# A change to a kernel

A Trainium2 kernel in raw Bass. Each change is traced through the code before it is run; then its result is given, and at the end why.

## The inputs

From the reference program:

~~~python
D_MODEL = 1024
BATCH = 1
SEQ = 256
DEPTH = 1
DEC_BATCH = 8
DEC_SEQ = 8
PAST_LEN = 2048
PAGE_SIZE = 128
SSD_INNER = 2 * D_MODEL
SSD_HEAD_DIM = 64
SSD_HEADS = SSD_INNER // SSD_HEAD_DIM
SSD_STATE = 128
SSD_GROUPS = 4
SSD_HPG = SSD_HEADS // SSD_GROUPS
CONV_K = 4
CONV_DIM = SSD_INNER + 2 * SSD_GROUPS * SSD_STATE
SSD_CHUNK = 128
GLA_HEADS = 4
GLA_KEY_DIM = D_MODEL // 2
GLA_VAL_DIM = D_MODEL
GLA_DK = GLA_KEY_DIM // GLA_HEADS
GLA_DV = GLA_VAL_DIM // GLA_HEADS
GLA_GATE_RANK = 16
GLA_TAU = 16.0
GLA_CHUNK = 64
N_EXPERTS = 16
N_EXPERT_GROUPS = 4
EXPERTS_PER_GROUP = N_EXPERTS // N_EXPERT_GROUPS
TOP_K = 2
EXPERT_FF = D_MODEL // 2
EPS = 1e-6
IN_SIZES = (SSD_INNER, CONV_DIM, SSD_HEADS, GLA_KEY_DIM, GLA_KEY_DIM, GLA_VAL_DIM, GLA_VAL_DIM,
            GLA_GATE_RANK, D_MODEL, D_MODEL)
IN_DIM = sum(IN_SIZES)
IN_OFFSETS = tuple(int(o) for o in np.cumsum(IN_SIZES)[:-1])
kernel_name = "hybrid_ssd_gla_moe_adaln_step"
~~~

The reference program's inputs, by name, type and shape:

~~~text
x_prompt: float32 [1, 256, 1024]
x_sample: float32 [8, 8, 1024]
c_prompt: float32 [1, 1024]
c_sample: float32 [8, 1024]
state_conv: float32 [1, 8, 3, 3072]
state_ssm: float32 [1, 8, 32, 64, 128]
state_gla: float32 [1, 8, 4, 128, 256]
w_ada: float32 [1, 1024, 6144]
b_ada: float32 [1, 6144]
norm1_w: float32 [1, 1024]
w_in: float32 [1, 1024, 10288]
conv_w: float32 [1, 4, 3072]
conv_b: float32 [1, 3072]
dt_bias: float32 [1, 32]
a_log: float32 [1, 32]
d_skip: float32 [1, 32]
ssd_norm_w: float32 [1, 2048]
w_ssd_br: float32 [1, 2048, 1024]
gla_gate_up: float32 [1, 16, 512]
gla_gate_b: float32 [1, 512]
gla_norm_w: float32 [1, 256]
w_gla_br: float32 [1, 1024, 1024]
merge_b: float32 [1, 2048]
w_out: float32 [1, 1024, 1024]
norm2_w: float32 [1, 1024]
w_router: float32 [1024, 16]
router_bias: float32 [16]
w_exp_gate: float32 [1, 16, 1024, 512]
w_exp_up: float32 [1, 16, 1024, 512]
w_exp_down: float32 [1, 16, 512, 1024]
final_norm_w: float32 [1024]
~~~

## The kernel

This version passes the check below. Parts that the changes do not touch are left out, as marked.

~~~python
from contextlib import ExitStack
import numpy as np
import concourse.bass as bass
from concourse import mybir
ALU = mybir.AluOpType
ACT = mybir.ActivationFunctionType
AX = mybir.AxisListType
F32 = mybir.dt.float32
U8 = mybir.dt.uint8
P = 128
D = 1024
KT = D // P
NP_, NS, ST = 256, 8, 8
NSAMP = NS * ST
T = NP_ + NSAMP
NSEQ = 1 + NS
HEADS, HD, NSTATE, GROUPS = 32, 64, 128, 4
PAIRS = HEADS // 2
PPG = PAIRS // GROUPS
GH, GDK, GDV = 4, 128, 256
# ... lines 21 to 30 left out
TAU = 16.0
R = 6
# ... lines 33 to 40 left out
V_ADA, V_N1, V_N2, V_FIN, V_CB, V_SSDN, V_MRG = 0, 48, 56, 64, 72, 96, 112
V_CW, V_GB, V_GN, V_DS = 128, 224, 228, 230
NV = V_DS + PAIRS
C_ID, C_U, C_R, C_ONE, C_CM, C_DM, C_RS, C_US, C_RSS, C_SEQ, C_PR = 0, 128, 256, 384, 512, 832, 1152, 1472, 1536, 1600, 1608
# ... lines 45 to 67 left out
C_GB = C_P3 + 12
C_GLA = C_GB + 4
# ... lines 70 to 78 left out
LEAD = R - 2
def build(nc, d):
    ctx = ExitStack()
    with ctx:
        def sb(name, shape, dt=F32):
            return ctx.enter_context(nc.sbuf_tensor(name, shape, dt))
        def sem(name):
            return ctx.enter_context(nc.semaphore(name))
# ... lines 87 to 90 left out
        vec = sb("vec", [P, NV])
        hF = sb("hF", [P, KT, T])
# ... lines 93 to 97 left out
        oF = sb("oF", [P, KT, T])
        rF = sb("rF", [P, KT, T])
# ... lines 100 to 102 left out
        mod = sb("mod", [P, 48, NSEQ])
        modA = sb("modA", [P, KT, NSEQ])
        scF = sb("scF", [P, KT, NSEQ])
        rst = sb("rst", [P, T])
# ... lines 107 to 119 left out
            def take(self, *dims, part=P):
                n = int(np.prod(dims))
                a = self.region[0:part, self.at:self.at + n]
                self.at += n
                assert self.at <= self.width, (self.at, self.width)
                if len(dims) == 2:
                    a = a.rearrange("p (a b) -> p a b", a=dims[0])
                if len(dims) == 3:
                    a = a.rearrange("p (a b c) -> p a b c", a=dims[0], b=dims[1])
                return a
# ... lines 130 to 156 left out
        eb = ssd.take(192)
# ... lines 158 to 161 left out
        prc = Carve(pre, 32 * 9 + 128 + 256 + 2 * T + 256)
        dtx = prc.take(3, HEADS)
        dta = prc.take(3, HEADS)
        csT = prc.take(3, HEADS)
        wdec = prc.take(4, HEADS)
# ... lines 167 to 173 stand in the diff
        gbF = moe.take(KT, T)
        rs4 = moe.take(GROUPS, T)
        sgt = moe.take(4, T)
# ... lines 177 to 214 left out
        x2 = zF[:, 0:KT, :]
        osq = regA[:, 0:KT * T].rearrange("p (k t) -> p k t", t=T)
        rsg = gF
# ... lines 218 to 221 left out
        ident = cst[:, C_ID:C_ID + P]
        upper = cst[:, C_U:C_U + P]
        after = cst[:, C_R:C_R + P]
        ones = cst[:, C_ONE:C_ONE + P]
# ... lines 226 to 234 left out
        TT = [(0, P, P), (P, 2 * P, P), (NP_, T, NSAMP)]
        s_first = sem("s_first")
        s_used = sem("s_used")
        s_ready = [sem(f"s_ready{i}") for i in range(R)]
# ... lines 239 to 244 left out
        s_nsq = sem("s_nsq")
        s_nss = sem("s_nss")
        s_nvar = sem("s_nvar")
# ... lines 248 to 253 stand in the diff
        s_gate = sem("s_gate")
        s_gxv = sem("s_gxv")
# ... lines 256 to 287 left out
        s_csa = sem("s_csa")
        s_btr = sem("s_btr")
        s_btc = sem("s_btc")
        s_cb = sem("s_cb")
        s_cbc = sem("s_cbc")
# ... lines 293 to 299 stand in the diff
        s_L = sem("s_L")
        s_Lx = sem("s_Lx")
# ... lines 302 to 317 left out
        s_osd = sem("s_osd")
        s_sil = sem("s_sil")
# ... lines 320 to 325 left out
        s_mxv = sem("s_mxv")
# ... lines 327 to 370 left out
        def expert_chunk(eng, e, j):
            eng.wait_ge(s_ready[expert_slot(j)], 16 * e + 16 * ((C_MOE + j) // R + 1))
# ... lines 373 to 375 left out
        class Chain:
# ... lines 377 to 381 left out
            def wait(self):
                self.eng.wait_ge(self.s, self.n)
# ... lines 384 to 396 left out
        def tile_done(eng, g):
            i, half = tile_chunk(g)
            eng.wait_ge(s_used if half else s_first, i + 1)
        @block.sync
        def _(sp):
            def load(i):
                if i >= R:
                    sp.wait_ge(s_used, i - R + 1)
                sp.dma_start(ring[:, i % R, :], d["w"][i]).then_inc(s_ready[i % R], 16)
# ... lines 406 to 451 left out
            nxt = C_P3 + LEAD
            for q in range(PAIRS):
                while nxt <= C_P3 + 3 * q // 4 + R - 1 and nxt < C_MOE:
                    load(nxt)
                    nxt += 1
# ... lines 457 to 463 stand in the diff
            sp.dma_start(x2, d["x"]).then_inc(s_x, 16)
            for i in range(nxt, C_MOE + R):
                load(i)
            def next_expert(e, j):
                sp.wait_ge(s_used, 6 * e + (C_MOE + j + 1))
                sp.dma_start(ring[:, expert_slot(j), :], d["w"][6 * e + (C_MOE + R + j)]).then_inc(
# ... lines 470 to 497 left out
            sp.dma_start(d["y"], hF[:, :, :]).then_inc(s_out, 16)
# ... lines 499 to 505 left out
        def _(pe):
            def chunk(i):
                pe.wait_ge(s_ready[i % R], 16 * (i // R + 1))
                return w8(i)
            def proj(g, rhs=None):
                i, half = tile_chunk(g)
# ... lines 512 to 514 left out
                for k in range(KT):
                    mm = pe.matmul(pj[g % 2][:, 0:T], w[:, k, half * P:half * P + P], hF[:, k, :],
                                   start=(k == 0), stop=(k == KT - 1))
                mm.then_inc(s_used if half else s_first, 1)
# ... lines 519 to 525 left out
            def ada_turn(c, out):
                pe.wait_ge(s_adc, c + 1)
                for half in range(2):
                    mm = pe.transpose(out[:, half * NSEQ:(half + 1) * NSEQ], adaS[:, c % 2, half * P:half * P + P],
# ... lines 530 to 539 stand in the diff
                    if c >= 2:
                        pe.wait_ge(s_adc, c - 1)
                    ada(c, b[2 + c % 2])
                if c:
                    pe.wait_ge(s_ld0, 16 * 3)
# ... lines 545 to 551 stand in the diff
            mm.then_inc(s_glr, 1)
            proj(0)
            pe.wait_ge(s_glrc, 1)
# ... lines 555 to 597 left out
            def gla_o(hd):
# ... lines 599 to 606 left out
                for v in range(2):
# ... lines 608 to 613 left out
                    for s in range(NS):
                        mm = pe.matmul(o[:, NP_ + ST * s:NP_ + ST * s + ST], sgi[:, s, v * P:v * P + P],
                                       qg[:, ST * s:ST * s + ST], start=False, stop=True,
                                       skip_group_check=True)
# ... lines 618 to 639 left out
            def sums():
# ... lines 641 to 654 left out
                pe.matmul(b[2][0:HEADS, NP_:T], dta[0:NSAMP, 2, :], upper_s, start=True, stop=True).then_inc(s_cs, 1)
# ... lines 656 to 675 left out
            for s in range(N2):
                if True:
# ... lines 678 to 705 left out
                        sums()
                    if 24 <= s < 27:
# ... lines 708 to 722 stand in the diff
                            mm.then_inc(s_oss, 1)
            ada_turn(23, b[5][:, 256:256 + 2 * NSEQ])
            for q in range(PAIRS):
# ... lines 726 to 728 left out
                if q:
                    pe.wait_ge(s_xdt, 2 * q)
# ... lines 731 to 747 stand in the diff
                              start=True, stop=True).then_inc(s_csb, 1)
                before, afterwards = p3_tiles(q)
# ... lines 750 to 764 left out
                pe.wait_ge(s_sin[q % 2], 16 * (q // 2 + 1))
                for s in range(NS):
# ... lines 767 to 772 stand in the diff
                pe.wait_ge(s_bm, g + 1)
                for half in range(2):
                    bank = b[5] if half == 0 else b[3]
                    if half == 0:
# ... lines 777 to 784 left out
                    for s in range(4):
                        mm = pe.matmul(bank[:, s * P:s * P + P], bm[0:NSAMP, 4 * half + s, :], xd[0:NSAMP, 3, :],
# ... lines 787 to 801 left out
            def tile(w, half, src, k0, first, last):
                for k in range(KT):
                    mm = pe.matmul(pj[half][:, 0:T], w[:, k, half * P:half * P + P], src[:, k0 + k, :],
                                   start=(first and k == 0), stop=(last and k == KT - 1), skip_group_check=True)
                mm.then_inc(s_used if half else s_first, 1)
            pe.wait_ge(s_ev, 80)
            pe.wait_ge(s_onv, 14)
            for c in range(4):
                w = chunk(C_GLA + c)
                for half in range(2):
                    if c:
                        pe.wait_ge(s_mxv, 2 * c + half - 1)
                    tile(w, half, oF, 0, True, True)
            pe.wait_ge(s_ynv, 21)
            for c in range(4):
                for h in range(2):
                    w = chunk(C_SSD + 2 * c + h)
                    for half in range(2):
# ... lines 820 to 825 stand in the diff
                for half in range(2):
# ... lines 827 to 834 stand in the diff
                                   start=(k == 0), stop=(k == KT - 1))
            mm.then_inc(s_rtp, 1)
            for t, (c0, c1, rows) in enumerate(TT):
                for half in range(2):
                    n = 2 * t + half
                    if n >= 4:
                        pe.wait_ge(s_htc, n - 3)
                    for k in range(4):
                        mm = pe.transpose(b[2 + n % 4][0:rows, k * P:k * P + P], hF[:, 4 * half + k, c0:c1], ident)
                    mm.then_inc(s_ht, 1)
            pe.wait_ge(s_rtv, ROUTER_OS)
            for t, rows in enumerate((P, P, NSAMP)):
                for u in range(t):
                    pe.matmul(b[1][:, 64 + t * E:64 + t * E + E], ones, os_[:, u, :], start=(u == 0), stop=False)
# ... lines 849 to 953 left out
        def seqs(a):
            return a[:, NP_:T].rearrange("p (s t) -> p s t", t=ST)
        @block.scalar
        def _(act):
            act.dma_start(scF[:, :, :], d["c"]).then_inc(s_ldc, 16)
            for dst, src in ((oF[:, :, :], "x"), (cst[:, :], "cst"), (vec[:, :], "vec")):
                act.dma_start(dst, d[src]).then_inc(s_ld0, 16)
            for dst, src in ((wgl[:, :, :], d["wgl"]), (gup[:, :], d["gup"]), (lvw[:, :], d["lvm"]),
# ... lines 962 to 965 left out
                act.dma_start(dst, src).then_inc(s_ld1, 16)
            act.wait_ge(s_ldc, 16)
            act.activation(scF[:, :, :], scF[:, :, :], ACT.Silu).then_inc(s_silc, 1)
# ... lines 969 to 974 stand in the diff
                    act.wait_ge(s_adt, c - 1)
                act.activation(adaS[:, c % 2, :], src[0:NSEQ, 0:256], ACT.Copy).then_inc(s_adc, 1)
            for c in range(8):
# ... lines 978 to 983 stand in the diff
            act.activation(glr[:, :], b[1][0:RANK, 0:T], ACT.Copy).then_inc(s_glrc, 1)
            def evac(g):
                tile_done(act, g)
                src = pj[g % 2][:, 0:T]
                if g < 4:
                    act.activation(qF[:, g, :], src, ACT.Copy, scale=float(GDK) ** -0.5).then_inc(s_ev, 1)
                elif g < 8:
                    act.activation(kF[:, g - 4, :], src, ACT.Copy).then_inc(s_ev, 1)
                elif g < 16:
                    if g >= 10:
                        act.wait_ge(s_vtr, g - 9)
                    act.activation(vst[:, g % 2, :], src, ACT.Copy).then_inc(s_ev, 1)
                elif g < 24:
                    act.activation(rF[:, g - 16, :], src, ACT.Copy).then_inc(s_ev, 1)
                elif g < 48:
# ... lines 999 to 1004 left out
                    act.activation(row[:, S0:EXTW].rearrange("p (s t) -> p s t", t=SW)[:, :, 3:SW], seqs(src),
                                   ACT.Copy).then_inc(s_ev, 1)
                elif g < 64:
# ... lines 1008 to 1012 left out
                    act.activation(zF[:, g - 48, :], src, ACT.Copy).then_inc(s_ev, 1)
                elif g < 72:
                    if g == 64:
                        act.wait_ge(s_onv, 14)
                    act.activation(rF[:, g - 64, :], src, ACT.Copy).then_inc(s_ev, 1)
                else:
                    t = g - 72
                    act.activation(gbF[:, t, :], src, ACT.Sigmoid,
                                   bias=vec[:, V_MRG + 8 + t:V_MRG + 9 + t]).then_inc(s_ev, 1)
# ... lines 1022 to 1025 left out
            act.activation(gax, gax, ACT.Exp, scale=-1.0).then_inc(s_gxa, 1)
            act.wait_ge(s_gxa, 2)
            act.activation(gax, gax, ACT.Ln, bias=1.0).then_inc(s_gxa, 1)
            for g in range(1, 16):
                evac(g)
            for s in range(N2):
                for j in (2 * s, 2 * s + 1):
                    if j < NL * GH and j % NL:
                        hd, lv, size, n = level_of(j)
                        act.wait_ge(s_ge, 8 * hd + lv)
                        act.activation(ebuf[:, j % 2, 0:n], ebuf[:, j % 2, 0:n], ACT.Exp,
                                       scale=1.0 / TAU).then_inc(s_gexp, 1)
                if s in F_SLOT:
                    hd = F_SLOT.index(s)
                    act.wait_ge(s_kde, hd + 1)
                    act.activation(ekd, ekd, ACT.Exp, scale=1.0 / TAU).then_inc(s_kdx, 1)
# ... lines 1042 to 1044 left out
                    act.activation(eg, gF[:, hd, NP_:T], ACT.Exp, scale=1.0 / TAU).then_inc(s_kdx, 1)
# ... lines 1046 to 1048 left out
                for hd in range(GH):
                    if s == F_SLOT[hd] + 2:
                        act.wait_ge(s_o, hd + 1)
                        for v in range(2):
                            act.activation(oF[:, 2 * hd + v, :], b[2 + v][:, 0:T], ACT.Copy).then_inc(s_oc, 1)
                    if s == F_SLOT[hd] + 4:
# ... lines 1055 to 1057 left out
                        act.activation(gfin, b[4][:, 0:GDV], ACT.Copy).then_inc(s_gpfc, 1)
# ... lines 1059 to 1063 left out
                if s == 21:
# ... lines 1065 to 1067 left out
                    act.activation(dta, dta, ACT.Exp, scale=-1.0).then_inc(s_dta, 1)
                    act.wait_ge(s_dta, 3)
                    act.activation(dta, dta, ACT.Ln, bias=1.0).then_inc(s_dta, 1)
                if s == 23:
                    act.activation(rF[:, :, :], rF[:, :, :], ACT.Silu).then_inc(s_sil, 1)
                    act.wait_ge(s_cs, 1)
                    act.wait_ge(s_dtv, 6)
                    act.activation(wdec[:, 0:3, :], b[1][:, 96:192].rearrange("p (a b) -> p a b", a=3),
                                   ACT.Exp).then_inc(s_csa, 1)
                    act.activation(wdec[0:NSAMP, 3, :], b[1][0:NSAMP, 192:224], ACT.Exp).then_inc(s_csa, 1)
# ... lines 1078 to 1107 stand in the diff
                act.wait_ge(s_pf, q + 1)
                if q >= 2:
                    act.wait_ge(s_pf_out[q % 2], 16 * (q // 2))
                act.activation(fin2[:, q % 2, :], b[2][:, T:T + P], ACT.Copy).then_inc(s_pfc, 1)
                for t in afterwards:
                    evac(48 + t)
            for g in range(GROUPS):
                act.activation(zF[:, 4 * g:4 * g + 4, :], zF[:, 4 * g:4 * g + 4, :], ACT.Silu).then_inc(s_sil, 1)
# ... lines 1116 to 1119 left out
            for t in range(8):
                evac(72 + t)
                if t < GROUPS:
                    act.wait_ge(s_ysm, t + 1)
                    act.activation(zF[:, 4 * t:4 * t + 4, :], xsF[:, 4 * t:4 * t + 4, :], ACT.Square).then_inc(s_ysq, 1)
            act.wait_ge(s_ynv, 4)
            act.activation(rs4, rs4, ACT.Sqrt).then_inc(s_ysd, 1)
# ... lines 1127 to 1133 stand in the diff
                           ACT.Sigmoid).then_inc(s_rta, 1)
            act.activation(scr[0:NSAMP, 2, :], b[1][0:NSAMP, 2 * E:3 * E], ACT.Sigmoid).then_inc(s_rta, 1)
            for n in range(6):
                t, half = divmod(n, 2)
                rows = TT[t][2]
                act.wait_ge(s_ht, n + 1)
                act.activation(hT[0:rows, t, half * 512:half * 512 + 512], b[2 + n % 4][0:rows, :],
                               ACT.Copy).then_inc(s_htc, 1)
            with act.If(few(act)):
                def first_half(e, v):
                    act.wait_ge(s_xt2, e + 1)
                    act.activation(heF[:, v, 0:4, :], b[0][:, 0:4 * CAP].rearrange("p (k c) -> p k c", k=4),
                                   ACT.Copy).then_inc(s_hea, 1)
                first_half(0, 0)
                def two(i, first, last):
                    for v in range(2):
# ... lines 1150 to 1159 left out
                        act.activation(yE[0:CAP, v, 0:512], pj[0][0:CAP, :], ACT.Copy).then_inc(s_eya, 1)
                expert_pairs(act, two)
                for n in range(6):
                    t, half = divmod(n, 2)
                    c0, c1, rows = TT[t]
                    act.wait_ge(s_yt, n + 1)
                    act.activation(yacc[:, 4 * half:4 * half + 4, c0:c1],
                                   b[n % 2][:, :].rearrange("p (k c) -> p k c", k=4)[:, :, 0:rows],
                                   ACT.Copy).then_inc(s_ytc, 1)
            with act.Else():
                act.wait_ge(s_ctr, 1)
                act.activation(combF[0:E, :], b[2][0:E, 0:T], ACT.Copy).then_inc(s_ctc, 1)
                for e in range(E):
                    act.wait_ge(s_cbb, e + 1)
                    act.activation(combB[:, e, :], b[4 + e % 2][:, 0:T], ACT.Copy).then_inc(s_cbx, 1)
# ... lines 1175 to 1188 left out
        def _(pool):
# ... lines 1190 to 1193 left out
            for s in range(N2 + 1):
# ... lines 1195 to 1207 left out
                if s in F_SLOT:
# ... lines 1209 to 1215 left out
                    pool.tensor_tensor(qg, qF[:, hd, NP_:T], eg, ALU.mult).then_inc(s_kdm, 1)
# ... lines 1217 to 1231 left out
                if s == 22:
                    pool.wait_ge(s_dtv, 4)
                    pool.tensor_tensor(dtm[0:NSAMP], dta[0:NSAMP, 2:3, :].to_broadcast([NSAMP, NS, HEADS]),
                                       seqm.unsqueeze(2).to_broadcast([NSAMP, NS, HEADS]), ALU.mult).then_inc(s_dtm, 1)
            for q in range(PAIRS):
                g = q // PPG
                if q % PPG == 0:
                    if q:
                        pool.wait_ge(s_sn, 2 * q)
                    else:
# ... lines 1242 to 1245 left out
                            pool.wait_ge(s_sgo[i], 16 * 8)
                        pool.wait_ge(s_pst, 16 * GH)
# ... lines 1248 to 1254 stand in the diff
                o_ = xdd[:, q % 2]
                hs = slice(2 * q, 2 * q + 2)
# ... lines 1257 to 1261 left out
                pool.tensor_tensor(byhead(o_[:, 0:2]), byhead(x_[:, 0:2]),
                                   wdec[:, 0:2, hs].unsqueeze(3).to_broadcast([P, 2, 2, HD]), ALU.mult).then_inc(s_xdd, 1)
                pool.tensor_tensor(byhead(o_[:, 2:3]), byhead(x_[:, 0:1]),
                                   wdec[:, 2:3, hs].unsqueeze(3).to_broadcast([P, 1, 2, HD]), ALU.mult).then_inc(s_xdd, 1)
                pool.tensor_tensor(byhead(o_[0:NSAMP, 3:4]), byhead(x_[0:NSAMP, 2:3]),
                                   wdec[0:NSAMP, 3:4, hs].unsqueeze(3).to_broadcast([NSAMP, 1, 2, HD]),
# ... lines 1268 to 1271 left out
                pool.tensor_tensor(byhead(so[:, q % 2]), byhead(sn[:, q % 2]),
                                   EB[:, :, hs].unsqueeze(3).to_broadcast([P, NS, 2, HD]), ALU.mult).then_inc(s_sm, 1)
# ... lines 1274 to 1297 left out
        def masked_cb(dve, g):
            dve.wait_ge(s_cb, g + 1)
            o_ = cbm[:, g % 2, :]
            if g == 0:
                for i in range(2):
                    dve.memset(cbm[64:P, i, NP_:T], 0.0)
            dve.tensor_tensor(o_[:, 0:NP_], b[3][:, 0:NP_], cmask[:, 0:NP_], ALU.mult).then_inc(s_cbc, 1)
            dve.tensor_tensor(o_[0:NSAMP, NP_:T], b[3][0:NSAMP, NP_:T], cmask[0:NSAMP, NP_:T], ALU.mult).then_inc(s_cbc, 1)
            dve.tensor_copy(o_[:, T:T + P], b[3][:, T:T + P]).then_inc(s_cbc, 1)
        @block.vector
        def _(dve):
            nv = Chain(dve, s_nv)
            st = Chain(dve, s_set)
# ... lines 1311 to 1343 stand in the diff
                                  ALU.add).then_inc(s_gxv, 1)
            dve.wait_ge(s_gxv, 4)
# ... lines 1346 to 1348 left out
            for hd in range(GH):
                dve.tensor_tensor_scan(gF[:, hd, :], reset, gx[:, hd, :], 0.0, ALU.mult, ALU.add).then_inc(s_gxv, 1)
# ... lines 1351 to 1388 left out
            def new_states(hd, bp):
# ... lines 1390 to 1395 left out
                for j in range(2):
                    s = 2 * bp + j
                    dve.scalar_tensor_tensor(sgo[:, bp % 2, j, :], sgi[:, s, :], eg[:, ST * s + ST - 1:ST * s + ST],
                                             b[4][:, j * GDV:(j + 1) * GDV], ALU.mult, ALU.add).then_inc(s_gsa, 1)
            def conv(ct):
# ... lines 1401 to 1408 left out
                if ct == 0:
                    st.wait()
                else:
                    cv.wait()
                cv(dve.tensor_scalar(cvo[:, 0:n], row[:, 0:n], w[0], vec[:, V_CB + c:V_CB + c + 1],
                                     ALU.mult, ALU.add))
                for i in (1, 2):
                    cv.wait()
                    cv(dve.scalar_tensor_tensor(cvo[:, 0:n], row[:, i:i + n], w[i], cvo[:, 0:n], ALU.mult, ALU.add))
                cv.wait()
# ... lines 1419 to 1422 left out
            on = Chain(dve, s_onv)
            for s in range(N2 + 1):
# ... lines 1425 to 1444 left out
                for hd in range(GH):
                    if s == F_SLOT[hd] + 1:
# ... lines 1447 to 1451 left out
                        dve.tensor_tensor(kdm[0:NSAMP], b[4][0:NSAMP, 2 * P:3 * P].unsqueeze(1).to_broadcast([NSAMP, NS, P]),
                                          seqm.unsqueeze(2).to_broadcast([NSAMP, NS, P]), ALU.mult).then_inc(s_kdc, 1)
# ... lines 1454 to 1457 left out
                if s == 21:
                    dve.wait_ge(s_dtp, 1)
                    dve.tensor_tensor(dtx[:, 0:2, :], b[0][:, 0:64].rearrange("p (a b) -> p a b", a=2),
                                      dtb[:, :].unsqueeze(1).to_broadcast([P, 2, HEADS]), ALU.add).then_inc(s_dtv, 1)
                    dve.tensor_tensor(dtx[0:NSAMP, 2, :], b[0][0:NSAMP, 64:96], dtb[0:NSAMP, :], ALU.add).then_inc(s_dtv, 1)
                if s == 22:
                    dve.wait_ge(s_dtv, 2)
                    dve.wait_ge(s_dta, 4)
                    dve.scalar_tensor_tensor(dtx, dtx, 0.0, dta, ALU.max, ALU.add).then_inc(s_dtv, 1)
                    dve.wait_ge(s_dtv, 3)
                    dve.scalar_tensor_tensor(dta, dtx, -1.0, aex[:, :].unsqueeze(1).to_broadcast([P, 3, HEADS]),
# ... lines 1469 to 1473 left out
                if s == 24:
                    dve.wait_ge(s_oc, 2 * GH)
                    dve.wait_ge(s_kdm, 2 * GH)
                    dve.tensor_tensor(osq, oF[:, :, :], oF[:, :, :], ALU.mult).then_inc(s_osq, 1)
                    dve.wait_ge(s_gpf, GH)
# ... lines 1479 to 1509 stand in the diff
                hs = slice(2 * q, 2 * q + 2)
                dve.wait_ge(s_xt, q + 1)
# ... lines 1512 to 1517 left out
                dve.tensor_tensor(x_[:, 0:2].rearrange("p a (h c) -> p a h c", h=2),
                                  b[0][:, 0:2 * P].rearrange("p (a h c) -> p a h c", a=2, h=2),
                                  dtx[:, 0:2, hs].unsqueeze(3).to_broadcast([P, 2, 2, HD]), ALU.mult).then_inc(s_xdt, 1)
                dve.tensor_tensor(x_[0:NSAMP, 2].rearrange("p (h c) -> p h c", h=2),
                                  b[0][0:NSAMP, 2 * P:3 * P].rearrange("p (h c) -> p h c", h=2),
                                  dtx[0:NSAMP, 2, hs].unsqueeze(2).to_broadcast([NSAMP, 2, HD]), ALU.mult).then_inc(s_xdt, 1)
                for j in range(2):
# ... lines 1525 to 1528 left out
                    for t, (c0, c1, rows) in enumerate(TT):
                        dve.tensor_scalar(L[0:rows, j, c0:c1], b[1 + j][0:rows, c0:c1], csT[0:rows, t, h:h + 1], 0.0,
                                          ALU.subtract, ALU.min).then_inc(s_L, 1)
                for j in range(2):
                    h = 2 * q + j
                    dve.wait_ge(s_Lx, h + 1)
                    dve.wait_ge(s_cbc, 3 * g + 3)
# ... lines 1536 to 1542 stand in the diff
                                            ALU.mult, ALU.add))
                yv(dve.tensor_tensor(t2, b[4][:, T:512], eb, ALU.mult))
                yv.wait()
                yv(dve.tensor_tensor(xsF[:, q, P:T], xsF[:, q, P:T], t2, ALU.add))
                dve.wait_ge(s_sm, q + 1)
                for half in range(2):
                    dve.wait_ge(s_sn, 2 * q + half + 1)
                    bank = b[5] if half == 0 else b[3]
                    o_ = so[:, q % 2, 4 * half:4 * half + 4]
                    dve.tensor_tensor(o_, o_, bank[:, :].rearrange("p (a b) -> p a b", a=4), ALU.add).then_inc(s_sa, 1)
# ... lines 1553 to 1555 left out
            for g in range(GROUPS):
                dve.wait_ge(s_sil, 2 + g)
# ... lines 1558 to 1568 left out
            yn.wait()
            for t in range(NX):
                y_ = xsF[:, t, :]
                yn(dve.scalar_tensor_tensor(y_, y_, vec[:, V_SSDN + t:V_SSDN + t + 1], rs4[:, t // 4, :],
                                            ALU.mult, ALU.mult))
            dve.wait_ge(s_ev, 80)
            mv = Chain(dve, s_mxv)
            for t in range(8):
                dve.wait_ge(s_used if t % 2 else s_first, C_GLA + t // 2 + 1)
                mv(dve.tensor_tensor(gbF[:, t, :], gbF[:, t, :], pj[t % 2][:, 0:T], ALU.mult))
            for t in range(8):
                dve.wait_ge(s_used if t % 2 else s_first, C_SSD + 2 * (t // 2) + 2)
                dve.wait_ge(s_sil, 6 + t)
                mv(dve.tensor_tensor(rF[:, t, :], rF[:, t, :], pj[t % 2][:, 0:T], ALU.mult))
                mv.wait()
# ... lines 1584 to 1589 stand in the diff
                                               ALU.mult, ALU.add))
                chain(dve.tensor_tensor(seqs(tmp), seqs(src), mod[:, base + t, 1:].unsqueeze(2).to_broadcast([P, NS, ST]),
                                        ALU.mult))
                chain.wait()
                chain(dve.tensor_tensor(seqs(x_), seqs(x_), seqs(tmp), ALU.add))
            for t in range(8):
                dve.wait_ge(s_used if t % 2 else s_first, C_OUT + t // 2 + 1)
# ... lines 1597 to 1605 stand in the diff
                rt.wait()
            def first_largest(out, val, w, prio, tmp):
                step(dve.tensor_reduce(mx, val, AX.X, ALU.max))
                step(dve.tensor_tensor(tmp, val, mx.to_broadcast([P, 3, w]), ALU.is_equal))
                step(dve.tensor_tensor(tmp, tmp, prio.unsqueeze(1).to_broadcast([P, 3, w]), ALU.mult))
                step(dve.tensor_reduce(mx2, tmp, AX.X, ALU.max))
                step(dve.tensor_tensor(out, tmp, mx2.to_broadcast([P, 3, w]), ALU.is_equal))
# ... lines 1613 to 1616 left out
            st.wait()
            step(dve.tensor_tensor(bie, scr, rb[:, :].unsqueeze(1).to_broadcast([P, 3, E]), ALU.add))
            step(dve.tensor_tensor(pair[:, :, 0:3], bi[:, :, 0:3], bi[:, :, 1:4], ALU.add))
            step(dve.tensor_tensor(pair[:, :, 3:5], bi[:, :, 0:2], bi[:, :, 2:4], ALU.add))
# ... lines 1621 to 1637 left out
            def dstep(ins):
                ds_(ins)
                ds_.wait()
# ... lines 1641 to 1658 left out
            with dve.If(few(dve)):
# ... lines 1660 to 1677 left out
                for t, (c0, c1, rows) in enumerate(TT):
# ... lines 1679 to 1682 left out
                    dve.scalar_tensor_tensor(hT[0:rows, t, :], y2[0:rows, t, :], sel[0:rows, 1, 6 + t:7 + t],
                                             hT[0:rows, t, :], ALU.mult, ALU.add).then_inc(s_cmb, 1)
                dve.wait_ge(s_ytc, 6)
            with dve.Else():
                def two(i, first, last):
                    for v in range(2):
# ... lines 1689 to 1699 left out
                        for t in range(8):
# ... lines 1701 to 1703 left out
                            else:
                                if t == 0:
                                    dve.wait_ge(s_ya, 8 * e)
                                dve.tensor_tensor(yacc[:, t, :], yacc[:, t, :], pj[t % 2][:, 0:T], ALU.add).then_inc(s_ya, 1)
# ... lines 1708 to 1747 left out
def kernel(**inputs):
# ... lines 1749 to 1780 left out
    vec = np.concatenate([
# ... lines 1782 to 1817 left out
~~~

## The check

Each version is built for the chip and then run in the instruction-level simulator with its race detector on. The run must end, and the outputs must be finite and agree with the reference within bounds. A version can fail by a data race, a semaphore race, a deadlock, NaN or inf, wrong values, a read of memory that it has not written, or a refusal by the build. The simulator fills memory that was never written with NaN and refuses most reads of bytes that still belong to an earlier tile. The race detector takes semaphore waits and drains, with what follows from them, as order. Queue order serves between TensorE's matmuls and transposes, except in the row-tile case below; on another engine it does not order a compute instruction's write after an earlier compute instruction's read, whatever the distance. It also counts as data races, when nothing orders them, two engines on one PSUM bank and 32-partition quadrant, reads included; two matmuls from different row tiles of one tiling mode into one bank and quadrant; and two Pool instructions in which different Q7 cores both read or both write the same 16 partitions, the cores being counted from each operand's start partition. A wait on an engine's compute instruction covers its earlier compute instructions. Most reads of SBUF or PSUM bytes last written under another tensor's name are refused, padding included.

## Change 1, to the kernel above

~~~diff
--- before.py
+++ after.py
@@ -167,7 +167,6 @@
         EB = prc.take(NS, HEADS)
         dtm = prc.take(NS, HEADS)
         csF = prc.take(T)
-        ecsF = prc.take(T)
         sfin = Carve(bT[:, :, :].rearrange("p a b -> p (a b)"), 1536)
         fin2 = sb("fin2", [P, 2, P])
         moe = Carve(G, 9900)
@@ -248,6 +247,9 @@
         s_nsd = sem("s_nsd")
         s_nv = sem("s_nv")
         s_h = sem("s_h")
+        s_hk = sem("s_hk")
+        s_mp = sem("s_mp")
+        s_sq = sem("s_sq")
         s_mod = sem("s_mod")
         s_glr = sem("s_glr")
         s_glrc = sem("s_glrc")
@@ -293,7 +295,6 @@
         s_bm = sem("s_bm")
         s_xt = sem("s_xt")
         s_csb = sem("s_csb")
-        s_ebp = sem("s_ebp")
         s_ebc = sem("s_ebc")
         s_xdt = sem("s_xdt")
         s_xdd = sem("s_xdd")
@@ -457,7 +458,7 @@
                 ssd_out(q)
                 if q + 2 < PAIRS:
                     ssd_in(q + 2)
-            while nxt < C_GLA + 2:
+            while nxt < C_GLA + R:
                 load(nxt)
                 nxt += 1
             sp.wait_ge(s_yss, GROUPS)
@@ -530,10 +531,13 @@
                                       ident[0:NSEQ, 0:NSEQ])
                 mm.then_inc(s_adt, 1)
             def norm_sums(n, src):
-                pe.wait_ge(s_nsq, n)
+                pe.wait_ge(s_nsq, 1 if n == 1 else 2)
                 for k in range(KT):
                     mm = pe.matmul(b[0][:, 0:T], ones, src[:, k, :], start=(k == 0), stop=(k == KT - 1))
                 mm.then_inc(s_nss, 1)
+            def h_ready(n):
+                pe.wait_ge(s_h, n)
+                pe.wait_ge(s_mp, KT * n)
             pe.wait_ge(s_silc, 1)
             for c in range(9):
                 if c < 8:
@@ -545,7 +549,7 @@
                     ada_turn(c - 1, b[5][:, 2 * NSEQ * (c - 1):2 * NSEQ * c])
                 if c == 5:
                     norm_sums(1, hF)
-            pe.wait_ge(s_h, 1)
+            h_ready(1)
             pe.wait_ge(s_ld1, 16 * 9)
             for k in range(KT):
                 mm = pe.matmul(b[1][0:RANK, 0:T], wgl[:, k, :], hF[:, k, :], start=(k == 0), stop=(k == KT - 1))
@@ -708,15 +712,15 @@
                         b_turn(s - 24)
                     if s == 27:
                         cb(0)
-                    if s in (28, 29):
+                    if s in (25, 26):
                         pe.wait_ge(s_osq, 1)
-                        if s == 28:
-                            pe.wait_ge(s_csa, 5)
+                        if s == 25:
+                            pe.wait_ge(s_csa, 4)
                             pe.wait_ge(s_dtv, 6)
                         else:
                             pe.wait_ge(s_onv, 2)
                         for j in range(2):
-                            hd = 2 * (s - 28) + j
+                            hd = 2 * (s - 25) + j
                             for v in range(2):
                                 mm = pe.matmul(b[1 + j][:, 0:T], ones, osq[:, 2 * hd + v, :],
                                                start=(v == 0), stop=(v == 1))
@@ -731,17 +735,12 @@
                 for t, (c0, c1, rows) in enumerate(TT):
                     mm = pe.transpose(b[0][0:rows, t * P:t * P + P], xsF[:, q, c0:c1], ident)
                 mm.then_inc(s_xt, 1)
-                pe.wait_ge(s_csa, 5)
+                pe.wait_ge(s_csa, 4)
                 pe.wait_ge(s_onv, 4)
                 if q:
                     pe.wait_ge(s_L, 6 * q)
-                    pe.wait_ge(s_ebc, q)
+                    pe.wait_ge(s_ebc, 2 * q)
                     pe.wait_ge(s_pfc, q)
-                for j in range(2):
-                    mm = pe.matmul(b[1][64 * j:64 * j + 64, T:512],
-                                   ident[0:HEADS, 2 * q + j:2 * q + j + 1].to_broadcast([HEADS, HD]),
-                                   ecsF[0:HEADS, P:T], start=True, stop=True)
-                mm.then_inc(s_ebp, 1)
                 for j in range(2):
                     h = 2 * q + j
                     pe.matmul(b[1 + j][:, 0:T], ident[0:HEADS, h:h + 1].to_broadcast([HEADS, P]), csF[0:HEADS, :],
@@ -767,6 +766,7 @@
                     mm = pe.matmul(b[4][:, T + P + ST * s:T + P + ST * s + ST], sn[:, q % 2, s, :],
                                    bcF[:, 4 + g, NP_ + ST * s:NP_ + ST * s + ST], start=True, stop=True)
                 mm.then_inc(s_y, 1)
+                pe.wait_ge(s_ebc, 2 * q + 2)
                 pe.matmul(b[2][:, T:T + P], bT[:, 0, g * P:g * P + P], xd[:, 2, :], start=True, stop=False)
                 pe.matmul(b[2][:, T:T + P], bT[:, 1, g * P:g * P + P], xd[:, 1, :],
                           start=False, stop=True).then_inc(s_pf, 1)
@@ -820,6 +820,12 @@
                         if h == 0:
                             pe.wait_ge(s_mxv, 8 + 2 * (2 * c + half - 2) + 1 if c else 7 + half)
                         tile(w, half, xsF, h * KT, h == 0, h == 1)
+            def square_sum(t):
+                pe.wait_ge(s_sq, t + 1)
+                mm = pe.matmul(b[0][:, 0:T], ones, hF[:, t, :], start=(t == 0), stop=(t == KT - 1),
+                               skip_group_check=True)
+                if t == KT - 1:
+                    mm.then_inc(s_nss, 1)
             pe.wait_ge(s_mxv, 24)
             for c in range(4):
                 w = chunk(C_OUT + c)
@@ -827,8 +833,11 @@
                     if c:
                         pe.wait_ge(s_mxv, 24 + 3 * (2 * c + half - 2) + 2)
                     tile(w, half, gbF, 0, True, True)
-            norm_sums(2, hF)
-            pe.wait_ge(s_h, 2)
+                    if 2 * c + half >= 3:
+                        square_sum(2 * c + half - 3)
+            for t in range(5, 8):
+                square_sum(t)
+            h_ready(2)
             for t, (c0, c1, rows) in enumerate(TT):
                 for k in range(KT):
                     mm = pe.matmul(b[1][0:rows, t * E:(t + 1) * E], hF[:, k, c0:c1], wr[:, k, :],
@@ -969,6 +978,11 @@
             def root(n):
                 act.wait_ge(s_nvar, n)
                 act.activation(rst[:, :], rst[:, :], ACT.Sqrt).then_inc(s_nsd, 1)
+            def shift(n, base):
+                for k in range(KT):
+                    act.wait_ge(s_hk, KT * (n - 1) + k + 1)
+                    act.activation(hF[:, k, 0:NP_], hF[:, k, 0:NP_], ACT.Identity,
+                                   bias=mod[:, base + k, 0:1]).then_inc(s_mp, 1)
             def ada_copy(c, src):
                 act.wait_ge(s_used, c + 1 if c < 8 else C_P2 + 2 * (c - 8) + 2)
                 if c >= 2:
@@ -978,6 +992,7 @@
                 ada_copy(c, b[2 + c % 2])
                 if c == 6:
                     root(1)
+            shift(1, 0)
             act.wait_ge(s_ld1, 16 * 9)
             act.activation(aex[:, :], aex[:, :], ACT.Exp).then_inc(s_dta, 1)
             act.wait_ge(s_glr, 1)
@@ -1078,30 +1093,27 @@
                     act.activation(EB, b[1][:, 224:480].rearrange("p (a b) -> p a b", a=NS),
                                    ACT.Exp).then_inc(s_csa, 1)
                     act.activation(csF[0:HEADS, :], b[2][0:HEADS, 0:T], ACT.Copy).then_inc(s_csa, 1)
-                    act.activation(ecsF[0:HEADS, :], b[2][0:HEADS, 0:T], ACT.Exp).then_inc(s_csa, 1)
                 if 25 <= s < 28:
                     t = s - 25
                     rows = TT[t][2]
                     act.wait_ge(s_btr, t + 1)
                     act.activation(bT[0:rows, t, :], b[0][0:rows, :], ACT.Copy).then_inc(s_btc, 1)
-                if s == 31:
+                if s == 28:
                     act.wait_ge(s_onv, 4)
                     act.activation(rsg, rsg, ACT.Sqrt).then_inc(s_osd, 1)
             act.wait_ge(s_cvd, 5 * NCONV)
             act.activation(xsF[:, 12:16, :], xsF[:, 12:16, :], ACT.Silu).then_inc(s_slu, 1)
             for q in range(PAIRS):
-                act.wait_ge(s_ebp, q + 1)
-                act.wait_ge(s_L, 3 * (2 * q + 1))
                 if q:
                     act.wait_ge(s_yv, 3 * q - 1)
                 else:
                     act.wait_ge(s_ncv, 2 * NCONV)
-                act.activation(eb, b[1][:, T:512], ACT.Copy).then_inc(s_ebc, 1)
                 if q:
                     act.wait_ge(s_y, q)
                 for j in range(2):
                     act.wait_ge(s_L, 3 * (2 * q + j + 1))
                     act.activation(M[:, j, :], L[:, j, :], ACT.Exp).then_inc(s_Lx, 1)
+                    act.activation(eb[64 * j:64 * j + 64, :], b[1 + j][64 * j:64 * j + 64, P:T], ACT.Exp).then_inc(s_ebc, 1)
                 before, afterwards = p3_tiles(q)
                 for t in before:
                     evac(48 + t)
@@ -1127,7 +1139,11 @@
             for t in range(8):
                 act.activation(rF[:, t, :], rF[:, t, :], ACT.Sigmoid,
                                bias=vec[:, V_MRG + t:V_MRG + 1 + t]).then_inc(s_sil, 1)
+            for t in range(KT):
+                act.wait_ge(s_mxv, 24 + 3 * t + 3)
+                act.activation(hF[:, t, :], x2[:, t, :], ACT.Square).then_inc(s_sq, 1)
             root(2)
+            shift(2, 24)
             act.wait_ge(s_rtp, 1)
             act.wait_ge(s_set, 5)
             act.activation(scr[:, 0:2, :], b[1][:, 0:2 * E].rearrange("p (a b) -> p a b", a=2),
@@ -1248,7 +1264,7 @@
                         pool.wait_ge(s_cvd, 5 * NCONV)
                         pool.wait_ge(s_kdc, 2 * GH)
                         pool.wait_ge(s_gsa, 8 * GH)
-                        pool.wait_ge(s_csa, 5)
+                        pool.wait_ge(s_csa, 4)
                     pool.tensor_tensor(bm[0:NSAMP], bT[0:NSAMP, 2:3, g * P:g * P + P].to_broadcast([NSAMP, NS, P]),
                                        seqm.unsqueeze(2).to_broadcast([NSAMP, NS, P]), ALU.mult).then_inc(s_bm, 1)
                 x_ = xdt[:, q % 2]
@@ -1311,33 +1327,38 @@
             st(dve.memset(dtx, 0.0))
             for i in range(2):
                 st(dve.memset(ext[:, i, 0:3], 0.0))
-            def norm(n, src, scale_add=None):
-                dve.tensor_tensor(hF[:, :, :], src, src, ALU.mult).then_inc(s_nsq, 1)
+            def norm(n, src=None):
+                if src is not None:
+                    dve.tensor_tensor(hF[:, :, :], src, src, ALU.mult).then_inc(s_nsq, 1)
                 dve.wait_ge(s_nss, n)
                 dve.tensor_scalar(rst[:, :], b[0][:, 0:T], 1.0 / D, EPS, ALU.mult, ALU.add).then_inc(s_nvar, 1)
                 dve.wait_ge(s_nsd, n)
                 nv(dve.reciprocal(rst[:, :], rst[:, :]))
                 nv.wait()
-            def modulate(shift, scale, w):
-                nv(dve.scalar_tensor_tensor(modA[:, :, :], mod[:, scale:scale + 8, :], 1.0,
+            def scales(base, w):
+                nv(dve.scalar_tensor_tensor(modA[:, :, :], mod[:, base:base + 8, :], 1.0,
                                             vec[:, w:w + 8].unsqueeze(2).to_broadcast([P, KT, NSEQ]), ALU.add, ALU.mult))
                 nv.wait()
+            def modulate(src, shift):
                 for k in range(KT):
-                    dve.tensor_scalar(hF[:, k, 0:NP_], hF[:, k, 0:NP_], modA[:, k, 0:1], mod[:, shift + k, 0:1],
-                                      ALU.mult, ALU.add)
+                    dve.scalar_tensor_tensor(hF[:, k, 0:NP_], src[:, k, 0:NP_], modA[:, k, 0:1], rst[:, 0:NP_],
+                                             ALU.mult, ALU.mult).then_inc(s_hk, 1)
                 hs = hF[:, :, NP_:T].rearrange("p k (s t) -> p k s t", t=ST)
+                nv(dve.tensor_tensor(hF[:, :, NP_:T], src[:, :, NP_:T],
+                                     rst[:, NP_:T].unsqueeze(1).to_broadcast([P, KT, NSAMP]), ALU.mult))
+                nv.wait()
                 nv(dve.tensor_tensor(hs, hs, modA[:, :, 1:].unsqueeze(3).to_broadcast([P, KT, NS, ST]), ALU.mult))
                 nv.wait()
                 dve.tensor_tensor(hs, hs, mod[:, shift:shift + 8, 1:].unsqueeze(3).to_broadcast([P, KT, NS, ST]),
                                   ALU.add).then_inc(s_h, 1)
             dve.wait_ge(s_ld0, 16 * 3)
             norm(1, oF[:, :, :])
-            nv(dve.tensor_tensor(hF[:, :, :], oF[:, :, :], rst[:, :].unsqueeze(1).to_broadcast([P, KT, T]), ALU.mult))
             dve.wait_ge(s_adt, 8)
             dve.tensor_tensor(mod[:, 0:16, :], b[5][:, 0:16 * NSEQ].rearrange("p (a b) -> p a b", b=NSEQ),
                               vec[:, 0:16].unsqueeze(2).to_broadcast([P, 16, NSEQ]), ALU.add).then_inc(s_mod, 1)
             dve.wait_ge(s_mod, 1)
-            modulate(0, 8, V_N1)
+            scales(8, V_N1)
+            modulate(oF, 0)
             for hd in range(GH):
                 dve.wait_ge(s_gate, hd + 1)
                 dve.tensor_scalar(gx[:, hd, :], b[2 + hd % 2][:, 0:T], vec[:, V_GB + hd:V_GB + hd + 1], None,
@@ -1479,31 +1500,35 @@
                     dve.wait_ge(s_gs, 4 * GH)
                     for i in range(2):
                         st(dve.memset(L[64:P, i, NP_:T], 0.0)) if i == 0 else dve.memset(L[64:P, i, NP_:T], 0.0)
-                if s in (29, 30):
+                if s in (26, 27):
                     for j in range(2):
-                        hd = 2 * (s - 29) + j
+                        hd = 2 * (s - 26) + j
                         dve.wait_ge(s_oss, hd + 1)
                         if hd == 0:
                             dve.wait_ge(s_kdx, 2 * GH)
                         on(dve.tensor_scalar(rsg[:, hd, :], b[1 + j][:, 0:T], 1.0 / GDV, EPS, ALU.mult, ALU.add))
                 if s == 28:
                     masked_cb(dve, 0)
+                if s == 29:
+                    dve.wait_ge(s_osd, 1)
+                    on(dve.reciprocal(rsg, rsg))
+                if s in (30, 31):
+                    on.wait()
+                    for hd in (2 * s - 60, 2 * s - 59):
+                        for v in range(2):
+                            o_ = oF[:, 2 * hd + v, :]
+                            on(dve.scalar_tensor_tensor(o_, o_, vec[:, V_GN + v:V_GN + v + 1], rsg[:, hd, :],
+                                                        ALU.mult, ALU.mult))
+                if s == 32:
+                    on.wait()
+                    dve.wait_ge(s_sil, 1)
+                    on(dve.tensor_tensor(oF[:, :, :], oF[:, :, :], rF[:, :, :], ALU.mult))
                 if s and s % 2 == 0:
                     c = 7 + s // 2
                     dve.wait_ge(s_adt, c + 1)
                     dve.tensor_tensor(mod[:, 2 * c:2 * c + 2, :], b[5][:, 256:256 + 2 * NSEQ].rearrange("p (a b) -> p a b", b=NSEQ),
                                       vec[:, 2 * c:2 * c + 2].unsqueeze(2).to_broadcast([P, 2, NSEQ]),
                                       ALU.add).then_inc(s_mod, 1)
-            dve.wait_ge(s_osd, 1)
-            on(dve.reciprocal(rsg, rsg))
-            on.wait()
-            for hd in range(GH):
-                for v in range(2):
-                    o_ = oF[:, 2 * hd + v, :]
-                    on(dve.scalar_tensor_tensor(o_, o_, vec[:, V_GN + v:V_GN + v + 1], rsg[:, hd, :], ALU.mult, ALU.mult))
-            on.wait()
-            dve.wait_ge(s_sil, 1)
-            on(dve.tensor_tensor(oF[:, :, :], oF[:, :, :], rF[:, :, :], ALU.mult))
             for q in range(PAIRS):
                 g = q // PPG
                 x_ = xdt[:, q % 2]
@@ -1536,7 +1561,7 @@
                     dve.tensor_tensor(M[:, j, :], M[:, j, :], cbm[:, g % 2, 0:T], ALU.mult).then_inc(s_M, 1)
                 yv = Chain(dve, s_yv, 3 * q)
                 dve.wait_ge(s_y, q + 1)
-                dve.wait_ge(s_ebc, q + 1)
+                dve.wait_ge(s_ebc, 2 * q + 2)
                 if q:
                     yv.wait()
                 yv(dve.scalar_tensor_tensor(xsF[:, q, :], xsF[:, q, :], vec[:, V_DS + q:V_DS + q + 1], b[4][:, 0:T],
@@ -1584,6 +1609,7 @@
                 mv(dve.tensor_tensor(gbF[:, t, :], gbF[:, t, :], rF[:, t, :], ALU.add))
             dve.wait_ge(s_x, 16)
             dve.wait_ge(s_mod, 17)
+            scales(32, V_N2)
             def residual(src, base, t, chain, tmp):
                 x_ = x2[:, t, :]
                 chain(dve.scalar_tensor_tensor(x_[:, 0:NP_], src[:, 0:NP_], mod[:, base + t, 0:1], x_[:, 0:NP_],
@@ -1597,9 +1623,8 @@
                 residual(pj[t % 2], 16, t, mv, rs4[:, t % 2, :])
             mv.wait()
             st(dve.memset(scr, 0.5))
-            norm(2, x2)
-            nv(dve.tensor_tensor(hF[:, :, :], x2, rst[:, :].unsqueeze(1).to_broadcast([P, KT, T]), ALU.mult))
-            modulate(24, 32, V_N2)
+            norm(2)
+            modulate(x2, 24)
             rt = Chain(dve, s_rtv)
             def step(ins):
                 rt(ins)
~~~

### Trace

1. Hunks in order.
 - Buffers: `ecsF` dropped from `prc`. Semaphores: `s_hk`, `s_mp`, `s_sq` added and `s_ebp` removed.
 - SP: prefetch bound goes from `C_GLA + 2` to `C_GLA + R`.
 - PE: `norm_sums` waits on `s_nsq` 1 or 2; new `h_ready`; head sums move from s=28,29 to 25,26 with `s_csa` 4; the `ebp` matmuls are gone; `s_ebc` becomes 2q, plus a new wait 2q+2 before the `s_pf` matmuls; `square_sum` fills b[0].
 - ACT: new `shift`; no `ecsF` exp; `rsg` sqrt at 28; `eb` is now an Exp of b[1+j] rows 64j:64j+64; squares of x2 go into hF.
 - Pool: `s_csa` 4.
 - DVE: `norm`, `scales` and `modulate` rebuilt; normalisation of oF moves into steps 26 to 32; `s_ebc` 2q+2; `scales(32, V_N2)` moves before the residuals.

2. `s_csa` count. ACT at s=23 increments for `wdec[:, 0:3]`, `wdec[0:NSAMP, 3]`, EB and csF, giving 4. The printed waits in PE and Pool now ask for 4. No printed wait asks for 5.

3. `eb` values. b[1+j][:, 0:T] holds csF row h=2q+j on every partition. Rows 64j:64j+64, columns P:T, give 64 x 192, and `eb` is 192 wide. Exp of that broadcast equals the old broadcast of exp(csF). Input and output both start at partition 64j, and every column of csF was written by the ACT copy.

4. Does ACT read b[1+j] beside another engine? It first waits `s_L >= 3*(2q+j+1)`. At q=0, j=0 that is 3: DVE is done with b[1] and may be on b[2], another bank. At j=1 it is 6: both are done. PE writes b[2][:, T:T+P] for `s_pf` only after `s_ebc >= 2q+2`, so that write cannot meet the ACT read. PE's next pair needs `s_L` 6q, `s_ebc` 2q and `s_pfc` q before touching b[1] or b[2]. At q=15 these are 90, 30 and 15, matching two ebc increments per pair.

5. `eb` overwrite. DVE reads it in the second yv op of pair q-1, value 3(q-1)+2 = 3q-1, and ACT retains `s_yv >= 3*q - 1`. At q=0 the `s_ncv` wait stays. The removed `s_ebp` wait guarded only the removed matmul, and the removed `s_L` 3(2q+1) wait reappears inside the loop at j=0.

6. Could pair q lock up? ACT's two eb ops need only `s_L`. DVE produces `s_L` 6q+6 before waiting for pair q's own `s_Lx` counts, and PE's new wait comes after its y matmuls. DVE's `s_y` wait needs M, which needs `s_Lx`, issued by ACT without any wait on PE's later work. No cycle.

7. Head sums at PE s=25. They read osq, awaited by `s_osq`, made by DVE at s=24 after `s_oc` 8, so ACT's copies out of b[2] are over. `s_csa` 4 and `s_dtv` 6 cover the readers of b[1] and b[2] from `sums`. DVE at s=26 reads b[1] and b[2], hd=0,1, giving onv 2. PE at s=26 waits onv 2, then writes hd=2,3. DVE at s=27 brings onv to 4. PE step s against DVE step s is the same spacing as 29 against 29 before. DVE's ada wait in s=26 sits after the head block, so it cannot hold onv 2. The head of the DVE step (1425-1444) is left out and carries no verdict.

8. rsg aliases gF. Are gF's readers finished by s=26? The `s_kdx` 2*GH wait covers ACT's reads for `eg`, and DVE passed `s_kdm` 8 at s=24. The level arithmetic is unseen.

9. oF normalisation. ACT at s=28 waits onv 4 and takes the root. DVE at 29 waits `s_osd` and makes the reciprocal (5). Step 30: hd = 0,1, counts 6..9. Step 31: hd = 2,3, counts 10..13. Step 32: `on.wait()` at 13, `s_sil` 1, product 14. The DVE loop must reach 32: `s_mod` 17 means one plus sixteen even steps, 2..32, so N2 is 32. PE's later wait of 14 still matches.

10. Prefetch. Load C_GLA+5 waits `s_used >= C_GLA`, reached when the gate projections finish. Those depend on ACT evacuations, not on SP's x load, which follows `s_yss`. Slots are still released by `s_used`, so no overwrite.

11. First norm. DVE writes hF squares, nsq 1; PE sums; DVE waits nss 1 before overwriting hF. `nv.wait()` orders rst and modA before their use, including as a scalar operand. `s_hk` reaches 8; ACT waits k+1 and adds `mod[:, k, 0:1]`. DVE passed `s_mod` 1 earlier, and an hk wait covers earlier DVE work. Sample columns NP_:T are disjoint bytes from ACT's 0:NP_. PE waits `s_h` 1 and `s_mp` 8, the two final writers.
 ACT reaches `shift(1, 0)` after eight ada copies, and DVE's adt 8 needs the last of those copies only. No cycle.

12. Second norm. mxv is 8 after the first loop and 24 after the second. Residual t adds three, so ACT's `24 + 3*t + 3` is exactly its final add: 27 for t=0, 39 for t=4, 48 for t=7. Is hF free for ACT? PE's projections reading hF preceded the output tiles that DVE awaited through `s_first`/`s_used`, and the mxv wait carries that.

13. `square_sum`: t=0 runs after tile 3, t=4 after tile 7, and 5,6,7 after the loop. `start` at t=0 clears b[0] once. Output tiles use pj, printed separately from b[0]; a shared bank is not visible. Tile 3 waits mxv 29, and square_sum(0) then waits `s_sq` 1, which needs mxv 27. ACT's preceding sigmoids need nothing from PE's square sums. nss reaches 2 once.

14. `norm(2)` with src None skips nsq, so a later norm with a source makes it 2, matching the PE expression. nss 2 orders DVE's hF overwrite after every PE read and, through `s_sq`, after ACT's squares. `mv.wait()` settles x2 before `modulate(x2, 24)`. hk runs 9..16, `s_mp` reaches 16, and `h_ready(2)` asks 16. ACT's order squares, `root(2)`, `shift(2, 24)` follows DVE's order.

15. `scales(32, V_N2)` overwrites modA after `s_mod` 17. Its old DVE readers precede `s_h` 1, which PE awaited before projections that DVE later awaited, so the write is ordered. Arithmetic: (x·modA)·rst + shift equals the old (x·rst)·modA + shift to rounding.

16. Operands. Identity with a [P,1] bias is a plain affine activation. All new DVE operands are SBUF starting at partition 0, and ACT alone reads PSUM at 64. The carve shrinks and the net semaphore growth is two.

17. Weighing. No fault follows from the printed lines. The riskiest new access is ACT's Exp read of b[2] beside PE's `s_pf` write, closed by `pe.wait_ge(s_ebc, 2 * q + 2)`. The next is the split hF writers, closed by `h_ready`. Residual doubt is an unseen reader of hF gated by `s_h` alone, or unseen steps around 25 to 27. The forecast is a pass.

Verdict before the run: it passes the check (chance of passing: 86 in 100).

### Result

The version passed the check.

## Why change 1 passed

A near version failed with a data race:

~~~text
PsumBankConflict: PSUM bank conflict (core 0): PE WRITE(bank2) and the earlier Activation READ(bank2) both use PSUM bank 4, partitions 64-95, and nothing orders them: the earlier instruction is Activation instruction #198 and engine PE is only synchronized with Activation instructions through #197.
Prior Instruction I-5439 : ACT Activation out=[dt.float32@G_set+640896:[[9900, 64], [1, 192]]] in=[dt.float32@bank2_set+32896:[[512, 64], [1, 192]], 0, 1, 0] func=ActivationFunctionType.Exp  update:S[s_ebc]++1
[cut]
~~~

From that version to this one:

~~~diff
--- before.py
+++ after.py
@@ -767,4 +767,5 @@
                                    bcF[:, 4 + g, NP_ + ST * s:NP_ + ST * s + ST], start=True, stop=True)
                 mm.then_inc(s_y, 1)
+                pe.wait_ge(s_ebc, 2 * q + 2)
                 pe.matmul(b[2][:, T:T + P], bT[:, 0, g * P:g * P + P], xd[:, 2, :], start=True, stop=False)
                 pe.matmul(b[2][:, T:T + P], bT[:, 1, g * P:g * P + P], xd[:, 1, :],
~~~

The new `eb` Exp is the riskiest access. At j=1 it reads `b[1 + j][64 * j:64 * j + 64, P:T]`, which is `b[2]` on partitions 64 to 127. The `s_pf` matmuls then write `b[2][:, T:T + P]` across all partitions. The columns differ, but the Trainium skill's PSUM page guards by bank and 32-partition quadrant, and the check's stated rule is the same.

Before this change ACT's `eb` copy read `b[1][:, T:512]`, a different bank, so the pair did not exist.

The near version lacks `pe.wait_ge(s_ebc, 2 * q + 2)`. Its message shows a 64 by 192 Exp read of bank2 from partition 64, updating `s_ebc`. It is Activation instruction #198, and PE is synchronised only through #197. Instruction #197 is likely the j=1 Exp into `M`, reached through `s_Lx` and DVE's `s_M`, since the `eb` Exp follows it directly. The message does not name the PE instruction; the `s_pf` matmul right after the missing wait is the likely one. DVE's own `s_ebc` wait comes after `s_y`, so it gives PE nothing here.

With the wait, two increments per pair give 2q+2 only after both reads, so the write is ordered. The next pair's writes sit behind `s_L` 6q, `s_ebc` 2q and `s_pfc` q.

On a chip. No chip run of this version is shown, and a pass in the simulator leaves that open.

The trace in hindsight. The forecast was right. Step 4 decided it: it set ACT's read of `b[2]` against the `s_pf` write and closed it with the very wait that the near version lacks.

Step 6 is false where it says "ACT's two eb ops need only `s_L`". On ACT's queue they also stand behind `s_yv` 3q-1 and `s_y` q. Both belong to pair q-1, so its finding of no cycle stands.

The pass settles, for the simulator, the doubt in step 13 about `b[0]` and `pj` sharing a bank, and those in steps 7, 8 and 17 about unseen DVE lines, level arithmetic and readers of `hF`. These rested on left-out lines.

To carry over. When a change makes ScalarE read a PSUM bank and 32-partition quadrant that TensorE writes later, even in other columns, check that something orders TensorE behind that read, such as a wait on that read's own semaphore or on a later ScalarE compute instruction, because a wait that reaches only the preceding ScalarE instruction does not cover it.
